# A change to a kernel

A Trainium2 kernel in Tile for eight cores. Each change is traced through the code before it is run; then its result is given, and at the end why.

## The inputs

From the reference program:

~~~python
D_MODEL = 1024
BATCH = 1
SEQ = 512
DEPTH = 1
MLA_HEADS = 8
MLA_Q_RANK = 384
MLA_KV_RANK = 256
MLA_NOPE = 64
MLA_ROPE = 32
MLA_V = 64
ROPE_BASE = 10000.0
DIFF_HEADS = 4
DIFF_D = 64
IN_SPLITS = (MLA_Q_RANK, MLA_KV_RANK, MLA_ROPE,
             2 * DIFF_HEADS * DIFF_D, 2 * DIFF_HEADS * DIFF_D, DIFF_HEADS * 2 * DIFF_D)
IN_WIDTH = sum(IN_SPLITS)
IN_OFFSETS = tuple(int(v) for v in np.cumsum(IN_SPLITS)[:-1])
REL_BUCKETS = 32
REL_MAX_DIST = 128
MEM_LEN = 256
MEM_HEADS = 4
MEM_HEAD_DIM = D_MODEL // MEM_HEADS
D_FF = 2816
Q_BLOCK = 128
ALPHA = (2.0 * DEPTH) ** 0.25
BETA = (8.0 * DEPTH) ** -0.25
LN_EPS = 1e-5
RMS_EPS = 1e-6
kernel_name = "hybrid_mla_diffattn_macaron_deepnorm"
~~~

The reference program's inputs, by name, type and shape, before any split over the cores:

~~~text
x: bfloat16 [1, 512, 1024]
mem: bfloat16 [1, 256, 1024]
rel_bias: bfloat16 [32, 8]
ffn1_w1: bfloat16 [1, 1024, 2816]
ffn1_w3: bfloat16 [1, 1024, 2816]
ffn1_w2: bfloat16 [1, 2816, 1024]
ln1_g: bfloat16 [1, 1024]
ln1_b: bfloat16 [1, 1024]
w_in: bfloat16 [1, 1024, 2208]
q_norm_g: bfloat16 [1, 384]
kv_norm_g: bfloat16 [1, 256]
w_q_b: bfloat16 [1, 384, 768]
w_kv_b: bfloat16 [1, 256, 1024]
lam_q1: bfloat16 [1, 64]
lam_k1: bfloat16 [1, 64]
lam_q2: bfloat16 [1, 64]
lam_k2: bfloat16 [1, 64]
diff_norm_g: bfloat16 [1, 128]
w_gate: bfloat16 [1, 1024, 2048]
b_gate: bfloat16 [1, 2048]
w_up_mla: bfloat16 [1, 512, 1024]
w_up_diff: bfloat16 [1, 512, 1024]
w_o: bfloat16 [1, 1024, 1024]
ln2_g: bfloat16 [1, 1024]
ln2_b: bfloat16 [1, 1024]
mem_w_q: bfloat16 [1, 1024, 1024]
mem_w_kv: bfloat16 [1, 1024, 2048]
mem_w_o: bfloat16 [1, 1024, 1024]
ln3_g: bfloat16 [1, 1024]
ln3_b: bfloat16 [1, 1024]
ffn2_w1: bfloat16 [1, 1024, 2816]
ffn2_w3: bfloat16 [1, 1024, 2816]
ffn2_w2: bfloat16 [1, 2816, 1024]
ln4_g: bfloat16 [1, 1024]
ln4_b: bfloat16 [1, 1024]
~~~

## The kernel

This version passes the check below. Parts that the changes do not touch are left out, as marked.

~~~python
import math
import numpy as np
import concourse.bass as bass
from concourse import mybir
from concourse.replica_groups import get_dma_mask_from_physical, logical_to_physical_core_id
BF = mybir.dt.bfloat16
F16 = mybir.dt.float16
F32 = mybir.dt.float32
ALU = mybir.AluOpType
ACTF = mybir.ActivationFunctionType
AX = mybir.AxisListType
GROUPS = [list(range(8))]
SHARD = ("core_a", "core_b", "hbm")
ALPHA = 2.0 ** 0.25
NEG = -1e30
def input_shard_spec():
    return {
        "rel_bias": (None, SHARD),
        "ffn1_w1": (None, None, SHARD),
        "ffn1_w3": (None, None, SHARD),
        "ffn1_w2": (None, SHARD, None),
        "ffn2_w1": (None, None, SHARD),
# ... lines 23 to 29 left out
def _bucket(n):
    n = np.maximum(n, 0)
    nf = np.maximum(n, 1).astype(np.float32)
    large = 16 + (np.log(nf / np.float32(16)) / np.float32(math.log(128 / 16)) * np.float32(16)).astype(np.int32)
    large = np.minimum(large, 31)
    return np.where(n < 16, n, large)
# ... lines 36 to 38 left out
    same = (p[:, None] % 64 == p[None, :] % 64).astype(np.float32)
# ... lines 40 to 60 left out
def kernel(tc, ins, outs):
# ... lines 62 to 71 left out
    def gate(dmas, after):
        for d in dmas:
            tc.add_manual_dep(d.ins, after.ins.name,
                              mybir.DependencyInfo(mybir.DependencyClass.Sync, mybir.DependencyReason.DATA), reason="prefetch window")
    with (
        tc.sbuf_pool(name="sb", bufs=1) as sb,
        tc.psum_pool(name="ps", bufs=1) as ps,
        tc.tile_pool(name="dr", bufs=1, space=bass.MemoryType.DRAM) as dr,
        tc.manual_schedule(),
    ):
        def st(name, shape, dt, tag=None):
            return sb.tile(shape, dt, name=name, tag=tag or name)
        def pt(name, shape, bank, dt=F32):
            return ps.tile(shape, dt, name=name, tag=f"bank{bank}")
        def kk(j):
            return j // 2 + 4 * (j % 2)
# ... lines 88 to 92 left out
        def ffn_tiles(pfx):
            w13 = st(pfx + "_w13", [128, 8, 2, 352], BF, tag="w13")
            w2 = st(pfx + "_w2", [128, 3, 1024], BF, tag="w2")
            vs = [ins[f"{pfx}_w{i}"][0].rearrange("(k p) f -> p k f", p=128) for i in (1, 3)]
            return w13, w2, vs, ins[pfx + "_w2"][0]
# ... lines 98 to 124 left out
        lamv = st("lamv", [128, 4, 64], BF)
        for i, nm in enumerate(("lam_q1", "lam_k1", "lam_q2", "lam_k2")):
            pool_e.dma_start(out=lamv[:, i, :], in_=ins[nm][0:1, :].broadcast_to([128, 64]))
        mems = st("mems", [128, 2, 1024], BF, tag="wA")
# ... lines 129 to 135 left out
        gdr = dr.tile([1, 640], BF, name="gdr")
        hank = st("hank", [128, 512], BF)
        g0 = gdr[:]
        def bias_table():
            for i in range(2):
                gps = pt(f"gps{i}", [1, 320], 6 + i)
                pe.matmul(gps[:], lhsT=relb[:], rhs=ohb[:, i * 320:(i + 1) * 320], start=True, stop=True)
                dve.tensor_copy(gsb[:, i * 320:(i + 1) * 320], gps[:])
            sp.dma_start(out=gdr[:], in_=gsb[:])
            base_loads()
# ... lines 146 to 156 left out
        def base_loads():
            sp.dma_start(out=xown[0:64, :], in_=x_rows[:, 0:512])
            sp.dma_start(out=xown[64:128, :], in_=x_rows[:, 512:1024])
            for k0 in range(0, 8, 2):
                sp.dma_start(out=winc[:, k0:k0 + 2, :], in_=win_v[:, k0:k0 + 2, 0:672])
            sp.dma_start(out=hank[:], in_=bass.AP(tensor=g0.tensor, offset=g0.offset, ap=[[1, 128], [1, 512]]))
            sp.dma_start(out=rkt[64:128, :], in_=c_rk[bass.ds(pid * 64, 64), :])
            sp.dma_start(out=part[:], in_=c_par[bass.ds(pid, 1), :, :].rearrange("o p t -> (o p) t"))
            sp.dma_start(out=wqk[:, :, 0:64], in_=win_v[:, :, bass.ds(pid * 64 + 672, 64)])
            sp.dma_start(out=wqk[:, :, 64:128], in_=win_v[:, :, bass.ds(pid * 64 + 1184, 64)])
        paced = []
        def bulk(out_ap, in_ap, after=None, pace=True):
            d = sp.dma_start(out=out_ap, in_=in_ap)
            if pace and len(paced) >= 3:
                gate([d], paced[-3])
            if after is not None:
                gate([d], after)
            paced.append(d)
        idb = st("idb", [128, 128], BF)
        dve.tensor_copy(idb[:], sqf[:, 0:128])
# ... lines 177 to 197 left out
        def x_chunk(k):
            tp = pt(f"xtp{k}", [128, 4, 128], 6 + k % 2, BF)
            for t in range(4):
                pe.transpose(tp[:, t, :], xs[:, t, k * 128:(k + 1) * 128], idb[:])
            src = tp[:].rearrange("p t c -> p (t c)")
            if k % 2 == 0:
                dve.tensor_copy(xT[:, k, :], src)
            else:
                act.copy(xT[:, k, :], src)
        LANDED = ((0, 0, 256), (1, 0, 128), (1, 128, 256))
        HB = ((4, 1), (0, 4), (5, 3))
        PIECES = ((0, 256), (256, 128), (384, 128))
        def receivers(nm):
            return [st(f"{nm}rcv{q}", [128, 8, w], BF, tag=f"rcv{q}") for q, (_, w) in enumerate(PIECES)]
        MS = ((0, 128), (128, 128), (256, 96))
        def tails(name, tag):
            t = st(name, [128, 8 * 192 + 256], BF, tag=tag)
            return t[:, 0:1536].rearrange("p (k c) -> p k c", k=8), t[:, 1536:1792]
        def pack(eng, tail, w13, k0):
            k = slice(k0, k0 + 2)
            for o, n, d in ((256, 64, 0), (320, 32, 128)):
                eng.tensor_copy(tail[:, k, d:d + 2 * n].rearrange("p k (i c) -> p k i c", i=2), w13[:, k, :, o:o + n])
        def ffn(rhs, w13, w2, nm, cc, sems, rcv, tail, tail_silu, before=None):
# ... lines 221 to 242 left out
            sl = st(nm + "sl", [128, 3, 512], BF, tag="sl")
            act.activation(sl[64:128, 2, :], hp[2][0][0:64, :], ACTF.Silu)
            rows = [slice(h * 64 + 32, h * 64 + 64) for h in range(2)]
            for h, r in enumerate(rows):
                act.activation(tail_silu[r, :], hp[2][1][h * 64:h * 64 + 32, :], ACTF.Silu)
            dve.tensor_tensor(out=aT[0:64, 2, :], in0=hp[2][0][64:128, :], in1=sl[64:128, 2, :], op=ALU.mult)
            for h, r in enumerate(rows):
                dve.tensor_tensor(out=aT[64:96, 2, h * 256:h * 256 + 256], in0=hp[2][1][r, :], in1=tail_silu[r, :], op=ALU.mult)
            for m in range(2):
                act.activation(sl[:, m, :], hp[m][0][:], ACTF.Silu)
                dve.tensor_tensor(out=aT[:, m, :], in0=hp[m][1][:], in1=sl[:, m, :], op=ALU.mult)
            if before is not None:
                before(8, 0)
            outs_ = []
            for q, (c0, w) in enumerate(PIECES):
                snd = st(f"{nm}snd{q}", [128, 8, w], BF, tag=f"snd{q}")
                per = min(512 // w, 4)
                for g in range(0, 8 // per, 2):
                    ops = [pt(f"{nm}o{q}{g + e}", [128, per, w], (6, 7, 0, 1)[g + e] if q == 0 else ((2, 3), (6, 7))[q - 1][e]) for e in range(2)]
                    for ms in ((0, 2), (1,)):
                        for e, op in enumerate(ops):
                            for s in range(per):
                                t0 = (per * (g + e) + s) * 64
                                for m in ms:
                                    n = MS[m][1]
                                    for h in range(2):
                                        pe.matmul(op[h * 64:(h + 1) * 64, s, :], lhsT=aT[0:n, m, t0:t0 + 64],
                                                  rhs=w2[0:n, m, h * 512 + c0:h * 512 + c0 + w],
                                                  start=m == 0 and s == 0, stop=m == 1, skip_group_check=True)
                    for e, op in enumerate(ops):
                        dst = snd[:, per * (g + e):per * (g + e + 1), :]
                        if e == 0:
                            act.activation(dst, op[:], ACTF.Copy, scale=0.5)
                        else:
                            evac = dve.tensor_scalar(out=dst, in0=op[:], scalar1=0.5, scalar2=None, op0=ALU.mult)
# ... lines 278 to 287 left out
        def keep_warm(n):
            if n:
                wps = pt(f"wps{warm_count[0]}", [128, 512], 0)
                warm_count[0] += 1
                for _ in range(n):
                    pe.matmul(wps[:], lhsT=idb[:], rhs=warm[:], start=True, stop=True)
        def norm(ys, nm, fill=(lambda: None, lambda: None), cols=((0, 0, 256), (1, 0, 256))):
# ... lines 295 to 297 left out
            pe.matmul(sp_[:], lhsT=avg, rhs=epsv[:, 0:2], start=True, stop=False, skip_group_check=True)
            for i, (q, c0, c1) in enumerate(cols):
                dve.bn_stats(out=bs[:, i, :], in_=ys[q][:, c0:c1])
            mv = st(nm + "mv", [128, 2], F32, tag="mv")
# ... lines 302 to 308 left out
            d2 = st(nm + "d2", [128, 1], F32, tag="d2")
            act.activation(d2[:], sp_[:, 0:1], ACTF.Square, bias=mv[:, 0:1], scale=-1.0)
            std = st(nm + "std", [128, 1], F32, tag="std")
            act.activation(std[:], sp_[:, 1:2], ACTF.Sqrt, bias=d2[:], scale=1.0)
            rstd = st(nm + "rstd", [128, 1], F32, tag="rstd")
            def finish():
                dve.reciprocal(out=rstd[:], in_=std[:])
            return mean, rstd, finish
        def table(func):
            wsil = st(f"tab{len(tabs)}", [128, 1], F32, tag="tab")
            tabs.append(0)
            act.activation(wsil[:], ones1[:], func)
        tabs = []
        ones1 = st("ones1", [128, 1], F32)
        pool_e.memset(ones1[:], 1.0)
        def ln_T(ys, nm, gi, bi, fill=None, **kw):
# ... lines 325 to 329 left out
            dve.tensor_scalar(out=xh[:, 0:256], in0=ys[0], scalar1=mean[:], scalar2=rstd[:], op0=ALU.subtract, op1=ALU.mult)
            act.activation(xh[:, 256:512], ys[1], ACTF.Identity, bias=nmr[:], scale=rstd[:])
            tps = [pt(nm + f"tp{i}", [128, n], bank, F16) for i, (n, bank) in enumerate(((256, 7), (128, 6), (64, 3), (64, 2)))]
            hT = st(nm + "hT", [128, 8, 64], F16)
            for b in range(3):
# ... lines 335 to 342 left out
            for j in (4, 7, 5, 6):
# ... lines 344 to 347 left out
                else:
                    op = act.activation(hT[:, j, :], src, ACTF.Identity, bias=o, scale=g)
            hT_ops.append(op)
            if nm != "l1":
                keep_warm(3)
            return hT
        hT_ops = []
        def residual(yt, hT, start=True):
            for q in range(2):
                for b in (2 * q, 2 * q + 1):
                    for a in range(2):
                        for h in range(2):
                            pe.matmul(yt[q][h * 64:(h + 1) * 64, (b % 2) * 128:(b % 2) * 128 + 128],
                                      lhsT=hT[:, 2 * b + h, :], rhs=alh[:, a, :],
                                      start=start and b % 2 == 0 and a == 0, stop=False, skip_group_check=True)
        def reduce8(yt, rcv, pieces=range(len(PIECES)), start=False):
            for q in pieces:
                c0, w = PIECES[q]
                for r in range(8):
                    pe.matmul(yt[c0 // 256][:, c0 % 256:c0 % 256 + w], lhsT=idb[:], rhs=rcv[q][:, r, :], start=start and r == 0 and c0 % 256 == 0, stop=r == 7, skip_group_check=True)
        gT = st("gT", [128, 56], F32)
        bgh = st("bgh", [128, 2], F32)
        dgs = st("dgs", [128, 1], F32)
        lt = st("lt", [128, 2, 64], F32)
        ls = st("ls", [128, 2], F32)
        def side():
            gtp = pt("gtp", [128, 56], 4, BF)
            pe.transpose(gtp[:], gvec[:], idb[0:56, 0:56])
            dve.tensor_copy(gT[:], gtp[:])
            dve.tensor_scalar(out=dgs[:], in0=gT[:, grow["diff_norm_g"]:grow["diff_norm_g"] + 1], scalar1=0.4, scalar2=None, op0=ALU.mult)
            dve.tensor_scalar(out=bgh[:], in0=gT[:, 54:56], scalar1=0.5, scalar2=None, op0=ALU.mult)
            dve.tensor_tensor(out=lt[:, 0, :], in0=lamv[:, 0, :], in1=lamv[:, 1, :], op=ALU.mult)
            dve.tensor_tensor(out=lt[:, 1, :], in0=lamv[:, 2, :], in1=lamv[:, 3, :], op=ALU.mult)
            dve.tensor_reduce(out=ls[:], in_=lt[:], op=ALU.add, axis=AX.X)
        def x_ahead(k, m):
            if (k, m) == (4, 0):
                bias_table()
            if k == 8:
                side()
                return
            if m == (0 if k < 4 else 2):
                for c in ((0, 1) if k == 0 else (k + 1, k + 2) if k in (1, 3, 5) else ()):
                    x_chunk(c)
            if (k, m) in ((0, 0), (2, 0), (3, 1), (4, 2)):
                pack(dve, w13ta, w13a, {0: 0, 2: 2, 3: 4, 4: 6}[k])
# ... lines 393 to 398 left out
        def hAj(j):
            return hA[j // 4][:, :, j % 4, :]
        def send_h(cc, dst, hT, sems):
            for i, (j0, d) in enumerate(dst):
                n = d.shape[2]
                inc = cc.remote_dma_broadcast_einops(d.rearrange("p r j t -> p r (j t)"),
                                                     hT[:, j0:j0 + n, :].rearrange("p j t -> p (j t)"),
                                                     remote_sem=sems[i], repeat="R p f -> S p R f")
                cc.wait_inc(sems[i], inc, acquire=[d])
        with tc.collective(replica_groups=GROUPS, shared_outs=[r[:] for r in rcv1] + [hAt[:], cA[:], kvA[:]], sems=7) as cc:
# ... lines 409 to 418 left out
            def mem_turn(bank, t, k0, n):
                tp = pt(f"mtp{bank}", [128, n, 128], bank, BF)
                for k in range(n):
                    pe.transpose(tp[:, k, :], mems[:, t, (k0 + k) * 128:(k0 + k + 1) * 128], idb[:])
                return mT[:, k0:k0 + n, t * 128:(t + 1) * 128], tp[:]
            mkv = st("mkv", [128, 512], F16)
            le = st("le", [128, 2], F32)
            table(ACTF.Sqrt)
            gate([sp.dma_start(out=wvd[:], in_=win_v[:, :, bass.ds((pid // 2) * 128 + 1696, 128)])], p_sent)
            gate([sp.dma_start(out=wqb[:], in_=ins["w_q_b"][0].rearrange("(k p) f -> p k f", p=128))], p_sent)
            gate([sp.dma_start(out=wkvb[:], in_=ins["w_kv_b"][0].rearrange("(k p) f -> p k f", p=128))], p_sent)
            gate([sp.dma_start(out=rqt[64:128, :], in_=c_rq[:, :])], p_sent)
            wgs = st("wgs", [128, 8, 256], BF)
            gate([sp.dma_start(out=wgs[:], in_=ins["w_gate"][0].rearrange("(k p) f -> p k f", p=128))], p_sent)
            wu = st("wu", [128, 8, 1024], BF, tag="wA")
            wu_v = [ins[nm][0].rearrange("(k p) f -> p k f", p=128) for nm in ("w_up_mla", "w_up_diff")]
            bulk(wu[:, 0, :], wu_v[0][:, 0, :], p_sent, False)
            sq_v = {nm: ins[nm][0].rearrange("(k p) f -> p k f", p=128) for nm in ("w_o", "mem_w_q", "mem_w_o")}
            reduce8(y1, rcv1, (0, 1))
            act.copy(*mem_turn(2, 1, 4, 4))
            reduce8(y1, rcv1, (2,))
            late = [mem_turn(1, 1, 0, 4), mem_turn(0, 0, 0, 8)]
            def mem_evac():
                act.copy(*late[0])
                dve.tensor_copy(*late[1])
            def mem_rest():
                mem_ps.append(mem_values())
            def mem_values():
                mvp = pt("mvp", [128, 2, 128], 1)
                for t in range(2):
                    for k in range(8):
                        pe.matmul(mvp[:, t, :], lhsT=mT[:, k, t * 128:(t + 1) * 128], rhs=wmv[:, k, :], start=k == 0, stop=k == 7)
                return mvp
            mkp_ = []
            def mem_keys(ks):
                if not mkp_:
                    mkp_.append(pt("mkp", [128, 256], 0))
                mkp = mkp_[0]
                for k in ks:
                    pe.matmul(mkp[:], lhsT=wmk[:, k, :], rhs=mT[:, k, :], start=k == 0, stop=k == 7)
            mem_ps = []
            h1T = ln_T(y1, "l1", grow["ln1_g"], grow["ln1_b"], (mem_evac, mem_rest), cols=LANDED)
            mem_keys(range(8))
            act.copy(mkv[:, 256:512], mem_ps[0][:].rearrange("p a b -> p (a b)"))
            act.copy(mkv[:, 0:256], mkp_[0][:])
            send_h(cc, ((0, hA[0]), (4, hA[1])), h1T, cc.sems[3:5])
            for k in (1, 2):
                bulk(wu[:, k, :], wu_v[0][:, k, :], hT_ops[-1], False)
            cpa = pt("cpa", [128, 384], 2)
            cpb = pt("cpb", [128, 384], 3)
            for j in range(8):
                pe.matmul(cpa[0:64, 0:384], lhsT=h1T[:, j, :], rhs=winc[:, kk(j), 0:384], start=j == 0, stop=j == 7)
                pe.matmul(cpb[64:128, 0:288], lhsT=h1T[:, j, :], rhs=winc[:, kk(j), 384:672], start=j == 0, stop=j == 7)
            wq = st("wq", [128, 3, 128], F16)
            wk = st("wk", [128, 2, 128], F16)
            for b in range(3):
                g = gT[:, grow["q_norm_g"] + b:grow["q_norm_g"] + b + 1]
                dve.tensor_scalar(out=wq[:, b, 0:96], in0=wqb[:, b, :], scalar1=g, scalar2=None, op0=ALU.mult)
                dve.tensor_scalar(out=wq[:, b, 96:112], in0=wqb[:, b, 80:96], scalar1=g, scalar2=None, op0=ALU.mult)
                dve.tensor_scalar(out=wq[:, b, 112:128], in0=wqb[:, b, 64:80], scalar1=g, scalar2=None, op0=ALU.mult)
            for b in range(2):
                g = gT[:, grow["kv_norm_g"] + b:grow["kv_norm_g"] + b + 1]
                dve.tensor_scalar(out=wk[:, b, :], in0=wkvb[:, b, :], scalar1=g, scalar2=None, op0=ALU.mult)
            wkm = st("wkm", [128, 2, 128], F16)
            for b in range(2):
                for i in range(2):
                    dve.tensor_scalar(out=wkm[:, b, i * 64:i * 64 + 64], in0=wk[:, b, 64:128], scalar1=part[:, i:i + 1], scalar2=None, op0=ALU.mult)
            scr = st("scr", [128, 384], BF)
            ss = st("ss", [128, 1], F32)
            act.activation(scr[64:128, 0:256], cpb[64:128, 0:256], ACTF.Square, scale=256 ** -0.5, accum_out=ss[64:128, :])
            act.activation(scr[0:64, :], cpa[0:64, :], ACTF.Square, scale=384 ** -0.5, accum_out=ss[0:64, :])
            cstd = st("cstd", [128, 1], F32)
            act.activation(cstd[:], ss[:], ACTF.Sqrt, bias=epsv[:, 2:3], scale=1.0)
            cn = st("cn", [128, 384], F16)
            dve.memset(cn[64:128, 256:320], 0.0)
            kr1 = st("kr1", [128, 32], F32)
            kr2 = st("kr2", [128, 32], F32)
            dve.tensor_tensor(out=kr1[64:128, :], in0=cpb[64:128, 256:288], in1=rkt[64:128, 0:32], op=ALU.mult)
            dve.tensor_tensor(out=kr2[64:128, 0:16], in0=cpb[64:128, 272:288], in1=rkt[64:128, 32:48], op=ALU.mult)
            dve.tensor_tensor(out=kr2[64:128, 16:32], in0=cpb[64:128, 256:272], in1=rkt[64:128, 48:64], op=ALU.mult)
            for i in range(2):
                pool_e.tensor_tensor(out=cn[64:128, 320 + 32 * i:352 + 32 * i], in0=kr1[64:128, :], in1=kr2[64:128, :], op=ALU.add)
            rc = st("rc", [128, 1], F32)
            dve.reciprocal(out=rc[:], in_=cstd[:])
            dve.tensor_scalar(out=cn[0:64, 0:384], in0=cpa[0:64, 0:384], scalar1=rc[0:64, :], scalar2=None, op0=ALU.mult)
            act.activation(cn[64:128, 0:256], cpb[64:128, 0:256], ACTF.Copy, scale=rc[64:128, :])
            act.activation(le[:], ls[:], ACTF.Exp)
            keep_warm(2)
            qps = pt("qps", [128, 512], 6)
            kps = pt("kps", [128, 512], 7)
            def diff_qk(js):
                for j in js:
                    pe.matmul(qps[0:64, :], lhsT=wqk[:, kk(j), 0:64], rhs=hAj(j), start=j == 0, stop=j == 7)
                    pe.matmul(kps[64:128, :], lhsT=wqk[:, kk(j), 64:128], rhs=hAj(j), start=j == 0, stop=j == 7)
            diff_qk(range(0, 5))
            ctp = pt("ctp", [128, 3, 128], 1, F16)
            for b in range(3):
                pe.transpose(ctp[:, b, :], cn[:, b * 128:(b + 1) * 128], idh[:])
            cT = st("cT", [128, 384], F16)
            c_sent = dve.tensor_copy(cT[:], ctp[:].rearrange("p a b -> p (a b)"))
            inc = cc.remote_dma_broadcast_einops(cA[:].rearrange("p r j t -> p r (j t)"), cT[:],
                                                 remote_sem=cc.sems[5], repeat="R p f -> S p R f")
            cc.wait_inc(cc.sems[5], inc, acquire=[cA[:]])
            inc = cc.remote_dma_broadcast_einops(kvA[:], mkv[:], remote_sem=cc.sems[6], repeat="R p f -> S p R f")
            cc.wait_inc(cc.sems[6], inc, acquire=[kvA[:]])
        nlam = st("nlam", [128, 1], F32)
        dve.scalar_tensor_tensor(out=nlam[:], in0=le[:, 1:2], scalar=-0.2, in1=le[:, 0:1], op0=ALU.add, op1=ALU.subtract)
        g4 = st("g4", [128, 2, 512], BF)
        for k in range(3, 8):
            bulk(wu[:, k, :], wu_v[k // 4][:, k % 4, :], c_sent)
        wo = st("wo", [128, 8, 1024], BF, tag="wg0")
        for k in range(5):
            bulk(wo[:, k, :], sq_v["w_o"][:, k, :])
        wmq = st("wmq", [128, 8, 1024], BF, tag="wg1")
        w13b, w2b, vs, v2 = ffn_tiles("ffn2")
        g_sent_ = []
        def load_ffn2():
            for k0 in range(0, 8, 2):
                for i in range(2):
                    bulk(w13b[:, k0:k0 + 2, i, :], vs[i][:, k0:k0 + 2, :], g_sent_[0], False)
        S_BANKS = (4, 5, 0)
        class Unit:
            def __init__(self, n_, nm, i, qT, kT, vv, extra, dst, obank):
                self.idx, self.nm, self.i, self.qT, self.kT, self.vv, self.extra, self.dst, self.obank = n_, nm + str(i), i, qT, kT, vv, extra, dst, obank
                self.n = (i + 1) * 128
            def scores(self):
                i, n = self.i, self.n
                self.s = pt(self.nm + "s", [128, 512], S_BANKS[self.idx % 3])
                pe.matmul(self.s[:, 0:n], lhsT=self.qT[:, i * 128:(i + 1) * 128], rhs=self.kT[:, 0:n], start=True, stop=False, skip_group_check=True)
                self.extra(self.s, i, n)
            def peak(self):
                n = self.n
                self.m = st(self.nm + "nm", [128, 1], F32, tag=f"nm{self.idx % 3}")
                dve.tensor_reduce(out=self.m[:], in_=self.s[:, 0:n], op=ALU.max, axis=AX.X, negate=True)
            def soft(self):
                n = self.n
                self.p = st(self.nm + "p", [128, 512], F16, tag=f"p{self.idx % 3}")
                self.l = st(self.nm + "l", [128, 1], F32, tag=f"l{self.idx % 3}")
                act.activation(self.p[:, 0:n], self.s[:, 0:n], ACTF.Exp, bias=self.m[:], scale=1.0, accum_out=self.l[:])
            def invert(self):
                self.rl = st(self.nm + "rl", [128, 1], F32, tag=f"rl{self.idx % 2}")
                dve.reciprocal(out=self.rl[:], in_=self.l[:])
            def rescale(self):
                self.invert()
                self.spread()
            def spread(self):
                self.dg = st(self.nm + "dg", [128, 128], F16, tag=f"dg{self.idx % 2}")
                dve.tensor_scalar(out=self.dg[:], in0=idh[:], scalar1=self.rl[:], scalar2=None, op0=ALU.mult)
            def turn(self):
                self.tp = pt(self.nm + "tp", [128, 512], 6 + self.idx % 2)
                for b in range(self.i + 1):
                    pe.matmul(self.tp[:, b * 128:(b + 1) * 128], lhsT=self.p[:, b * 128:(b + 1) * 128], rhs=self.dg[:], start=True, stop=True)
            def flip(self):
                self.pT = st(self.nm + "pT", [128, 512], F16, tag=f"pT{self.idx % 2}")
                if self.i == 2 and self.idx >= 4:
                    act.copy(self.pT[:, 0:self.n], self.tp[:, 0:self.n])
                else:
                    dve.tensor_copy(self.pT[:, 0:self.n], self.tp[:, 0:self.n])
            def out(self):
                i = self.i
                op = pt(self.nm + "o", [128, 128], self.obank)
                for b in range(i + 1):
                    pe.matmul(op[:], lhsT=self.vv[:, b, :], rhs=self.pT[:, b * 128:(b + 1) * 128], start=b == 0, stop=b == i)
                o_ops.append(act.copy(self.dst[:, 2 * i:2 * i + 2, :].rearrange("p s t -> p (s t)"), op[:]))
        o_ops = []
        diff_qk(range(5, 8))
        act.copy(dk[0:64, :], kps[64:128, :])
        for c in (slice(384, 512), slice(0, 384)):
            dve.tensor_scalar(out=dq[0:64, c], in0=qps[0:64, c], scalar1=0.125, scalar2=None, op0=ALU.mult)
        vps = pt("vps", [128, 4, 128], 1)
        def values(ts):
            for t in ts:
                for j in range(8):
                    for h in range(2):
                        pe.matmul(vps[h * 64:(h + 1) * 64, t, :], lhsT=hA[j // 4][:, 2 * t + h, j % 4, :], rhs=wvd[:, kk(j), :], start=j == 0, stop=j == 7)
        values((0, 1))
        vD = st("vD", [128, 4, 128], F16)
        oD = st("oD", [128, 8, 64], F16)
        rD = st("rD", [128, 8, 64], F16)
        oM = st("oM", [128, 8, 64], F16)
        rM = st("rM", [128, 8, 64], F16)
        mq = st("mq", [128, 512], F16)
        mk = st("mk", [128, 512], F16)
        vM = st("vM", [128, 4, 128], F16)
        def diff_bias(sp_, i, n):
            pe.matmul(sp_[:, 0:n], lhsT=jb, rhs=hank[:, 512 - n:512], start=False, stop=True, skip_group_check=True)
        def causal(sp_, i, n):
            pe.matmul(sp_[:, i * 128:n], lhsT=idb[:], rhs=mkb, start=False, stop=True, skip_group_check=True)
        def mla_qk():
            pool_e.tensor_copy(mk[64:128, :].rearrange("p (r t) -> p r t", r=8), cA[64:128, :, 5, :])
            U[0].rescale()
            U[0].turn()
            qp = [pt(f"qp{i}", [128, 512], (2, 7)[i]) for i in range(2)]
            for b in range(3):
                for i in range(2):
                    r = slice(64 * i, 64 * i + 64)
                    pe.matmul(qp[i][r, :], lhsT=wq[:, b, r], rhs=cA[:, :, 2 * b, :], start=b == 0, stop=b == 2)
            kp = pt("kp", [128, 512], 3)
            for b in range(2):
                pe.matmul(kp[:], lhsT=wk[:, b, :], rhs=cA[:, :, 2 * b + 1, :], start=b == 0, stop=b == 1)
            return qp, kp
        def mla_v():
            vmp = pt("vmp", [128, 4, 128], 1)
            for t in range(4):
                for b in range(2):
                    for h in range(2):
                        pe.matmul(vmp[h * 64:(h + 1) * 64, t, :], lhsT=cA[:, 2 * t + h, 2 * b + 1, :], rhs=wkm[:, b, :], start=b == 0, stop=b == 1)
            return vmp
        units = [Unit(e, "d", i, dq, dk, vD, diff_bias, oD, 3) for e, i in enumerate((3, 2, 1, 0))]
        units += [Unit(4 + e, "m", i, mq, mk, vM, causal, oM, (1, 2, 1, 2)[e]) for e, i in enumerate((3, 2, 1, 0))]
        od = st("od", [128, 4, 64], F32)
        hBt = st("hB", [128, 4096], F16, tag="winc")
        hB = {}
        for j0, n in HB:
            hB[j0] = hBt[:, j0 * 512:(j0 + n) * 512].rearrange("p (r j t) -> p r j t", r=8, j=n)
        def hBj(j):
            j0 = 0 if j < 4 else 4 if j == 4 else 5
            return hB[j0][:, :, j - j0, :]
        rcv2 = receivers("f2")
        rG = st("rG", [128, 2, 8, 64], F16)
        with tc.collective(replica_groups=GROUPS, shared_outs=[rD[:], rM[:], hBt[:], oA[:], rG[:]] + [r[:] for r in rcv2], sems=13) as cc:
            U = units
            N = len(U)
            for e in range(3):
                U[e].scores()
                if e < 2:
                    U[e].peak()
                    U[e].soft()
            values((2, 3))
            sG = st("sG", [128, 2, 8, 64], F16)
            gps_ = {}
            g_ops = []
            todo = [(g, j) for g in range(2) for j in range(8)]
            def gate_part(n):
                for _ in range(n):
                    g, j = todo.pop(0)
                    if j == 0:
                        gps_[g] = pt(f"gate{g}", [128, 512], 2 + g)
                    pe.matmul(gps_[g][:], lhsT=wgs[:, kk(j), g * 128:(g + 1) * 128], rhs=hAj(j), start=j == 0, stop=j == 7)
                    if j == 7:
                        g_ops.append(act.activation(sG[:, g], gps_[g][:].rearrange("p (r t) -> p r t", r=8), ACTF.Tanh, bias=bgh[:, g:g + 1], scale=0.5))
                    if j == 7 and g == 1:
                        send_gate(1)
            def send_gate(g):
                g_sem = cc.sems[(11, 9)[g]]
                inc = cc.remote_dma_broadcast_einops(rG[:, g], sG[:, g], remote_sem=g_sem, rearrange="R p S f -> S p R f")
                cc.wait_inc(g_sem, inc, acquire=[rG[:, g]])
            qp, kp = mla_qk()
            act.copy(vD[:], vps[:])
            for t in range(N + 1):
                if 0 < t < N - 1:
                    U[t].turn()
                if t + 2 < N:
                    U[t + 2].peak()
                    U[t + 2].soft()
                if t + 1 < N:
                    U[t + 1].invert()
                    if t == N - 2:
                        U[t].flip()
                    U[t + 1].spread()
                if t < N and t != N - 2:
                    U[t].flip()
                if t == 0:
                    dve.tensor_tensor(out=mq[64:128, :], in0=qp[1][64:128, :], in1=rqt[64:128, :], op=ALU.mult)
                    act.activation(mq[0:64, :], qp[0][0:64, :], ACTF.Copy, scale=96 ** -0.5)
                    act.copy(mk[0:64, :], kp[0:64, :])
                if t == 2:
                    act.copy(vM[:], vmp[:])
                if t == N:
                    dve.scalar_tensor_tensor(out=od[:], in0=rD[:, 1::2, :], scalar=nlam[:], in1=rD[:, 0::2, :], op0=ALU.mult, op1=ALU.add)
                if t in (6, 8):
                    gate_part(1)
                if t >= 1:
                    U[t - 1].out()
                if t == N - 2:
                    U[N - 1].turn()
                if t + 3 < N:
                    U[t + 3].scores()
                if t == 1:
                    vmp = mla_v()
                if 1 <= t <= 5:
                    gate_part(2)
                if t >= 1:
                    if t - 1 in (3, 7):
                        r, o, i = (rD, oD, 0) if t - 1 == 3 else (rM, oM, 1)
                        inc = cc.remote_dma_broadcast_einops(r[:], o[:], remote_sem=cc.sems[i], rearrange="R p S f -> S p R f")
                        cc.wait_inc(cc.sems[i], inc, acquire=[r[:]])
                        if i == 0:
                            send_gate(0)
            osq = st("osq", [128, 256], BF)
            act.activation(osq[:], od[:].rearrange("p a b -> p (a b)"), ACTF.Square)
            gate_part(3)
            oss = pt("oss", [128, 2], 0)
            for a in range(2):
                pe.matmul(oss[:, a:a + 1], lhsT=osq[:, a * 128:(a + 1) * 128], rhs=onesd[:, 0:1], start=True, stop=True)
            ors = st("ors", [128, 2], F32)
            ove = st("ove", [128, 2], F32)
            dve.tensor_scalar(out=ove[:], in0=oss[:], scalar1=1e-6, scalar2=None, op0=ALU.add)
            pool_e.tensor_tensor(out=ors[:], in0=ove[:], in1=half[:].broadcast_to([128, 2]), op=ALU.pow)
            gate_part(1)
            g_sent = g_ops[-1]
            g_sent_.append(g_sent)
            for k in (5, 6, 7):
                bulk(wo[:, k, :], sq_v["w_o"][:, k, :], o_ops[-1] if k < 7 else g_sent, False)
            wmo = st("wmo", [128, 8, 1024], BF, tag="wB")
            for w, nm in ((wmq, "mem_w_q"), (wmo, "mem_w_o")):
                for k in range(0, 8, 2):
                    bulk(w[:, k:k + 2, :], sq_v[nm][:, k:k + 2, :], g_sent, False)
            load_ffn2()
            y2 = [pt(f"y2{q}", [128, 256], 4 + q)[:] for q in range(2)]
            residual(y2, h1T)
            omp = st("omp", [128, 4, 64], F16)
            odg = st("odg", [128, 2, 128], F16)
            orb = [pt(f"orb{a}", [128, 128], 2 + a) for a in range(2)]
            odn = st("odn", [128, 4, 64], F16)
            dve.tensor_tensor(out=omp[:], in0=rM[:, 0::2, :], in1=rM[:, 1::2, :], op=ALU.add)
            def diff_norm():
                for a in range(2):
                    dve.tensor_scalar(out=odg[:, a, :], in0=idh[:], scalar1=ors[:, a:a + 1], scalar2=None, op0=ALU.mult)
                    pe.matmul(orb[a][:], lhsT=onesh[:], rhs=odg[:, a, :], start=True, stop=True)
                for a in range(2):
                    dve.scalar_tensor_tensor(out=odn[:, 2 * a:2 * a + 2, :].rearrange("p a b -> p (a b)"), in0=od[:, 2 * a:2 * a + 2, :].rearrange("p a b -> p (a b)"),
                                             scalar=dgs[:], in1=orb[a][:], op0=ALU.mult, op1=ALU.mult)
            def project(yt, zT, w, pairs):
                for j, q in pairs:
                    for h in range(2):
                        pe.matmul(yt[q][h * 64:(h + 1) * 64, :], lhsT=zT[:, j, :],
                                  rhs=w[:, j, h * 512 + q * 256:h * 512 + q * 256 + 256],
                                  start=False, stop=j == 7, skip_group_check=True)
            def up(i, src, q):
                yp = pt(f"up{i}{q}", [128, 4, 64], (6, 1, 7, 0)[2 * i + q])
                for b in range(4):
                    for m in range(q, 8, 2):
                        pe.matmul(yp[:, m // 2, :], lhsT=wu[:, 4 * i + b, m * 128:(m + 1) * 128], rhs=src[:, b, :],
                                  start=b == 0 and m == q, stop=b == 3, skip_group_check=True)
                return yp
            def gated(i, yps, z, q):
                dve.scalar_tensor_tensor(out=z[:, q::2, :], in0=rG[:, q, 4 * i:4 * i + 4, :],
                                         scalar=1.0, in1=yps[:], op0=ALU.add, op1=ALU.mult)
            z0, z = [st(nm, [128, 8, 64], F16) for nm in ("z0", "z1")]
            u0 = [up(0, omp, 0)]
            diff_norm()
            u0.append(up(0, omp, 1))
            u1 = [up(1, odn, q) for q in range(2)]
            for q in range(2):
                gated(0, u0[q], z0, q)
                gated(1, u1[q], z, q)
                s_ = slice(q, 8, 2)
                dve.tensor_tensor(out=z[:, s_, :], in0=z0[:, s_, :], in1=z[:, s_, :], op=ALU.add)
            project(y2, z, wo, [(j, q) for j in (0, 2, 4, 6) for q in range(2)] + [(j, q) for q in range(2) for j in (1, 3, 5, 7)])
            table(ACTF.Sqrt)
            h2T = ln_T(y2, "l2", grow["ln2_g"], grow["ln2_b"])
            table(ACTF.Exp)
            mqT = st("mqT", [128, 8, 64], F16)
            mqp = [pt(f"mqp{g}", [128, 4, 64], 2 + g) for g in range(2)]
            y3 = [pt(f"y3{q}", [128, 256], 4 + q)[:] for q in range(2)]
            mnm = st("mnm", [128, 2], F32)
            mp = st("mp", [128, 2, 256], F16)
            ml = st("ml", [128, 2], F32)
            mrl = st("mrl", [128, 2], F32)
            mpT = st("mpT", [128, 2, 2, 128], F16)
            moT = st("moT", [128, 8, 64], F16)
            dg = [st(f"mdg{a}", [128, 128], F16) for a in range(2)]
            rb = st("mrb", [128, 2, 128], F32, tag="hm")
            for g in range(2):
                for js in (range(0, 4), range(4, 8)):
                    for m in range(4 * g, 4 * g + 4):
                        for j in js:
                            pe.matmul(mqp[g][:, m % 4, :], lhsT=wmq[:, kk(j), m * 128:(m + 1) * 128], rhs=h2T[:, j, :],
                                      start=j == 0 and m % 4 == 0, stop=j == 7, skip_group_check=True)
                dve.tensor_scalar(out=mqT[:, 4 * g:4 * g + 4, :], in0=mqp[g][:], scalar1=1.0 / 16, scalar2=None, op0=ALU.mult)
            for a in range(2):
                msp = pt(f"msp{a}", [128, 256], (1, 0)[a])
                for c in range(2):
                    for h in range(2):
                        m = 2 * (2 * a + h) + c
                        pe.matmul(msp[h * 64:(h + 1) * 64, :], lhsT=mqT[:, m, :], rhs=kvA[:, m, 0:256], start=c == 0, stop=c == 1)
                dve.tensor_reduce(out=mnm[:, a:a + 1], in_=msp[:], op=ALU.max, axis=AX.X, negate=True)
                act.activation(mp[:, a, :], msp[:], ACTF.Exp, bias=mnm[:, a:a + 1], scale=1.0, accum_out=ml[:, a:a + 1])
            for a in range(2):
                mtp = pt(f"mtp_{a}", [128, 2, 128], 2 + a)
                for c in range(2):
                    pe.matmul(mtp[:, c, :], lhsT=mp[:, a, c * 128:(c + 1) * 128], rhs=idh[:], start=True, stop=True)
                act.copy(mpT[:, a, :, :], mtp[:])
                dve.reciprocal(out=mrl[:, a:a + 1], in_=ml[:, a:a + 1])
                dve.tensor_scalar(out=dg[a][:], in0=idh[:], scalar1=mrl[:, a:a + 1], scalar2=None, op0=ALU.mult)
                if a == 0:
                    residual(y3, h2T)
                mrp = pt(f"mrp{a}", [128, 128], (1, 0)[a])
                pe.matmul(mrp[:], lhsT=onesh[:], rhs=dg[a][:], start=True, stop=True)
                act.copy(rb[:, a, :], mrp[:])
            for a in range(2):
                mop = pt(f"mop{a}", [128, 4, 64], 6 + a)
                for m in range(4 * a, 4 * a + 4):
                    hd = m // 2
                    for c in range(2):
                        pe.matmul(mop[:, m % 4, :], lhsT=kvA[:, m, 256 + c * 128:256 + (c + 1) * 128],
                                  rhs=mpT[:, a, c, (hd % 2) * 64:(hd % 2) * 64 + 64], start=c == 0, stop=c == 1)
                dve.tensor_tensor(out=moT[:, 4 * a:4 * a + 4, :].rearrange("p (h c) t -> p h c t", c=2), in0=mop[:].rearrange("p (h c) t -> p h c t", c=2),
                                  in1=rb[:, a, :].rearrange("p (h o t) -> p h o t", h=2, o=1).broadcast_to([128, 2, 2, 64]), op=ALU.mult)
            project(y3, moT, wmo, [(j, q) for j in range(4) for q in range(2)] + [(j, q) for q in range(2) for j in range(4, 8)])
            table(ACTF.Sqrt)
            h3T = ln_T(y3, "l3", grow["ln3_g"], grow["ln3_b"])
            bulk(w2b[:, 0:2, :], v2[0:256, :].rearrange("(k p) d -> p k d", p=128), hT_ops[-1], False)
            bulk(w2b[0:96, 2, :], v2[256:352, :], hT_ops[-1], False)
            for i, nm in enumerate(("ln4_g", "ln4_b")):
                for h in range(2):
                    bulk(g4[h * 64:(h + 1) * 64, i, :], ins[nm][0:1, h * 512:(h + 1) * 512].broadcast_to([64, 512]), hT_ops[-1], False)
            table(ACTF.Silu)
            w13t, tl2 = tails("w13t", "wA")
            for k0 in (0, 2, 4):
                pack(pool_e, w13t, w13b, k0)
            send_h(cc, [(j0, hB[j0]) for j0, _ in HB], h3T, cc.sems[2:4] + cc.sems[10:11])
            pack(pool_e, w13t, w13b, 6)
            keep_warm(2)
            ffn(hBj, w13b, w2b, "f2", cc, cc.sems[4:7], rcv2, tail=w13t, tail_silu=tl2)
            table(ACTF.Sqrt)
            y4 = [pt("y40", [128, 256], 4)[:], pt("y41", [128, 128], 5)[:], pt("y42", [128, 128], 1)[:]]
            xo = st("xo", [128, 512], F32)
            xo3 = st("xo3", [128, 512], BF)
            def gather4(q, start):
                for r in range(8):
                    pe.matmul(y4[q], lhsT=idb[:], rhs=rcv2[q][:, r, :], start=start and r == 0, stop=r == 7, skip_group_check=True)
            gather4(0, True)
            gather4(1, True)
            for b in range(4):
                for a in range(2):
                    for h in range(2):
                        d = y4[max(b - 1, 0)][h * 64:(h + 1) * 64, (128 if b == 1 else 0):(256 if b == 1 else 128)]
                        pe.matmul(d, lhsT=h3T[:, 2 * b + h, :], rhs=alh[:, a, :], start=b == 3 and a == 0, stop=False, skip_group_check=True)
            gather4(2, False)
            mean, rstd, finish = norm(y4, "l4", cols=((0, 0, 256), (1, 0, 128), (2, 0, 128)))
            o_parts = []
            for i, (o, n) in enumerate(((0, 256), (256, 128), (384, 128))):
                s = slice(o, o + n)
                dve.scalar_tensor_tensor(out=xo[:, s], in0=y4[i], scalar=mean[:], in1=g4[:, 0, s], op0=ALU.subtract, op1=ALU.mult)
                if i == 0:
                    finish()
                dve.scalar_tensor_tensor(out=xo3[:, s], in0=xo[:, s], scalar=rstd[:], in1=g4[:, 1, s], op0=ALU.mult, op1=ALU.add)
                if i != 1:
                    o_parts.append((oA[:, i // 2], xo3[:, 128 * i:128 * i + 256], cc.sems[(7, 12, 8)[i]]))
            for arm in tc.SwitchCoreId([mybir.EngineType.Pool]):
                me = arm.logical % 8
                cores = [logical_to_physical_core_id(arm.logical - me + r, arm.node_id_4, trn_type="TRN2") for r in range(8)]
                masks = [get_dma_mask_from_physical(c, cores[0]) for c in cores]
                for dst, src, sem in o_parts if me else ():
                    cc.remote_dma(dst[:, me, :], src, remote_sem=sem, pid=cores[0] % 8, routing_id=arm.pa.rid, dma_engine_mask=masks[me])
                if me == 0:
                    for dst, src, sem in o_parts:
                        cc.wait_inc(sem, sum(bin(k).count("1") for k in masks[1:]), acquire=[dst])
        ov = out[0].rearrange("(r t) (h q c) -> h q t r c", r=8, h=2, q=2)
        for q, h, eng in ((0, 0, sp), (0, 1, sp), (1, 0, sp), (1, 1, act)):
            o = h * 512 + q * 256
            eng.dma_start(out=out[0, 0:64, o:o + 256], in_=xo3[h * 64:h * 64 + 64, q * 256:q * 256 + 256])
        for q in range(2):
            for h, eng in enumerate((sp, act)):
                eng.dma_start(out=ov[h, q][:, 1:8, :], in_=oA[h * 64:h * 64 + 64, q, 1:8, :])
~~~

## The check

Each version is built for the chip and then run in the instruction-level simulator with its race detector on. The run must end, and the outputs must be finite and agree with the reference within bounds. A version can fail by a data race, a semaphore race, a deadlock, NaN or inf, wrong values, a read of memory that it has not written, or a refusal by the build. The simulator fills memory that was never written with NaN and refuses most reads of bytes that still belong to an earlier tile. Tile gives a tile its slot at its first write; tiles of one tag take their slots in the order in which the code first writes them, while other ready work may be reordered; a deadlock over slots is found when the kernel is built.

## Change 1, to the kernel above

~~~diff
--- before.py
+++ after.py
@@ -625,7 +625,7 @@
                         pe.matmul(vmp[h * 64:(h + 1) * 64, t, :], lhsT=cA[:, 2 * t + h, 2 * b + 1, :], rhs=wkm[:, b, :], start=b == 0, stop=b == 1)
             return vmp
         units = [Unit(e, "d", i, dq, dk, vD, diff_bias, oD, 3) for e, i in enumerate((3, 2, 1, 0))]
-        units += [Unit(4 + e, "m", i, mq, mk, vM, causal, oM, (1, 2, 1, 2)[e]) for e, i in enumerate((3, 2, 1, 0))]
+        units += [Unit(4 + e, "m", i, mq, mk, vM, causal, oM, (1, 0, 1, 0)[e]) for e, i in enumerate((3, 2, 1, 0))]
         od = st("od", [128, 4, 64], F32)
         hBt = st("hB", [128, 4096], F16, tag="winc")
         hB = {}
@@ -656,9 +656,13 @@
                         gps_[g] = pt(f"gate{g}", [128, 512], 2 + g)
                     pe.matmul(gps_[g][:], lhsT=wgs[:, kk(j), g * 128:(g + 1) * 128], rhs=hAj(j), start=j == 0, stop=j == 7)
                     if j == 7:
-                        g_ops.append(act.activation(sG[:, g], gps_[g][:].rearrange("p (r t) -> p r t", r=8), ACTF.Tanh, bias=bgh[:, g:g + 1], scale=0.5))
-                    if j == 7 and g == 1:
-                        send_gate(1)
+                        gates_done.append(g)
+            gates_done = []
+            def gate_out():
+                for g in gates_done:
+                    g_ops.append(act.activation(sG[:, g], gps_[g][:].rearrange("p (r t) -> p r t", r=8), ACTF.Tanh, bias=bgh[:, g:g + 1], scale=0.5))
+                    send_gate(g)
+                gates_done.clear()
             def send_gate(g):
                 g_sem = cc.sems[(11, 9)[g]]
                 inc = cc.remote_dma_broadcast_einops(rG[:, g], sG[:, g], remote_sem=g_sem, rearrange="R p S f -> S p R f")
@@ -696,17 +700,16 @@
                     U[t + 3].scores()
                 if t == 1:
                     vmp = mla_v()
-                if 1 <= t <= 5:
+                if 2 <= t <= 5:
                     gate_part(2)
                 if t >= 1:
                     if t - 1 in (3, 7):
                         r, o, i = (rD, oD, 0) if t - 1 == 3 else (rM, oM, 1)
                         inc = cc.remote_dma_broadcast_einops(r[:], o[:], remote_sem=cc.sems[i], rearrange="R p S f -> S p R f")
                         cc.wait_inc(cc.sems[i], inc, acquire=[r[:]])
-                        if i == 0:
-                            send_gate(0)
             osq = st("osq", [128, 256], BF)
             act.activation(osq[:], od[:].rearrange("p a b -> p (a b)"), ACTF.Square)
+            gate_out()
             gate_part(3)
             oss = pt("oss", [128, 2], 0)
             for a in range(2):
@@ -715,7 +718,8 @@
             ove = st("ove", [128, 2], F32)
             dve.tensor_scalar(out=ove[:], in0=oss[:], scalar1=1e-6, scalar2=None, op0=ALU.add)
             pool_e.tensor_tensor(out=ors[:], in0=ove[:], in1=half[:].broadcast_to([128, 2]), op=ALU.pow)
-            gate_part(1)
+            gate_part(3)
+            gate_out()
             g_sent = g_ops[-1]
             g_sent_.append(g_sent)
             for k in (5, 6, 7):
~~~

### Trace

1. The hunks in order.
 - `units +=`: `obank` of units 4..7 goes from banks (1, 2, 1, 2) to (1, 0, 1, 0).
 - `gate_part`: at j == 7 it no longer issues the Tanh or `send_gate(1)` but appends g to `gates_done`. A new `gate_out` issues the Tanh into `sG[:, g]`, appends to `g_ops` and calls `send_gate(g)` (sems 11 and 9).
 - Loop: `gate_part(2)` runs at t = 2..5 rather than 1..5, and `send_gate(0)` after the `rD` send goes. `gate_out()` is added after `osq`.
 - Tail: the last `gate_part(1)` becomes `gate_part(3)` followed by `gate_out()`.

2. Names. `gates_done = []` stands after the body of `gate_part`, and `send_gate` after that of `gate_out`. Both are closure variables looked up at the call. The first `gate_part` call is at t = 2, after `gates_done` and both functions are bound. In `gate_out`, g is local, and `gates_done.clear()` follows the loop, so the list is not altered while it is walked.

3. Does the matmul count still come to 16? The list `todo` holds (0,0)..(0,7),(1,0)..(1,7).
 - t = 2: g0 j 0,1. t = 3: j 2,3. t = 4: j 4,5. t = 5: j 6,7, and 0 enters `gates_done`.
 - t = 6: g1 j 0. t = 8: g1 j 1.
 - After `osq`: `gate_out` handles [0]; `gate_part(3)` gives g1 j 2,3,4.
 - Tail: `gate_part(3)` gives j 5,6,7, and 1 enters the list; `gate_out` handles [1].
 The sum is 8 + 1 + 1 + 3 + 3 = 16, with no pop from an empty list. Each g is emitted once, and `g_ops` is [g0, g1], so `g_sent = g_ops[-1]` is again the g1 Tanh.

4. Bank 2, a single slot because `bufs=1`. In code order its tiles are `qp0`, `gate0`, `orb0`. `qp0` is read by `act.activation(mq[0:64, :], qp[0][0:64, :]...)` at t = 0; `gate0` is first written at t = 2. `gate0` now lives until the first `gate_out`, past the places where units 5 and 7 used to write bank 2 (t = 6 and t = 8). Would a tile on bank 2 be written before that Tanh in code? Units 5 and 7 now use bank 0, so none is. `orb[0]` is first written in `diff_norm`, well after `gate_out`. The retargeted `obank` is what keeps a slot cycle out here.

5. Bank 3. Order: `kp` (read at t = 0), outputs of units 0..3 at t = 1..4, `gate1` from t = 6, `orb1`. Unit 3's `op` is read by `act.copy(self.dst...)` inside `out` at t = 4. That read depends only on earlier PE work, so `gate1` at t = 6 can obtain the slot. It frees at the second `gate_out`, before `diff_norm` writes `orb[1]`.

6. Bank 0, the new user. Scores go by `S_BANKS[idx % 3]`: units 2 and 5 are on bank 0.
 - Unit 2's scores are written before the loop, with `peak` and `soft` at t = 0.
 - Unit 5's scores are written at t = 2 (t + 3 = 5), with `peak` and `soft` at t = 3.
 - Unit 5's output: `U[t - 1].out()` at t = 6. The bank's previous tile is unit 5's own scores; could `out` clash with them? The output needs `pT`, which needs `tp`, which needs `p` from `soft`, so the scores are already read.
 - Unit 7's output at t = 8, after unit 5's copy to `oM`.
 - `oss` after the loop, behind unit 7's `act.copy`; then `up1` with q = 1 at (6, 1, 7, 0)[3] = 0, after `ove` reads `oss`.
 Each tile's readers precede the next tile's first write in the code. No scores of another unit land between: units 6 and 7 score into banks 4 and 5. The order is acyclic.

7. Bank 1: `vps` is read by `act.copy(vD[:], vps[:])` before t = 0, `vmp` is written at t = 1 and read at t = 2, unit 4's output is at t = 5, unit 6's at t = 7, and `up0` with q = 1 comes later. These are unmoved.

8. Accumulation bits. The Trainium skill's page on PSUM says that a first matmul clears bits over its whole bank on the quadrants it writes, so another group open in that bank on those quadrants would lose its sum. The `oM` output groups on bank 0 start at b == 0 and stop at b == i with no other live tile in that bank. `gate0` and `gate1` interleave with other matmuls, but each owns its bank for its whole span, so no foreign start reaches them.

9. Could the later Tanh close a cycle across engines or cores? ACT order at the end is unit 7's copy, `osq` Square, Tanh g0. `osq` waits for `od`, which waits for `rD` from all cores. Every core sends `rD` at t = 4 after unit 3's copy, and nothing up to there needs `rD`, `rM` or `rG`. So `od` completes, and Tanh g0 needs only PE work from t = 5. PE goes on with g1 j 2..4, then `oss`, which needs `osq`. DVE forms `ove`, Pool `ors`, and PE issues j 5..7 without depending on `ors`. The last Tanh follows. No line waits on a later one.

10. Order of sends. It was `rD`, `rG[:, 0]`, `rM`, `rG[:, 1]`; it becomes `rD`, `rM`, `rG[:, 0]`, `rG[:, 1]`, the same on every core because nothing here is core dependent. Do two sends share a semaphore? `rD` uses 0, `rM` 1, gates 11 and 9; `h3T` uses 2, 3, 10; `ffn` takes 4..6 and the output 7, 12, 8. Each wait has its own increments, and `sems=13` covers index 12.

11. Is `rG` consumed only after its wait? `gated` reads `rG[:, q, ...]` after `diff_norm` and `up`, behind both `cc.wait_inc(g_sem, inc, acquire=[rG[:, g]])` calls in code. Neither half of `rG` is read earlier in the printed lines. `sG[:, 0]` and `sG[:, 1]` are each written once and sent right after, so no source is overwritten in flight.

12. Operands. The Tanh keeps its shape: `gps_[g]` [128, 512] seen as [128, 8, 64] into `sG[:, g]`, bias `bgh`. ACT may read PSUM. The `obank` tile [128, 128] F32 is 512 bytes, within a 2 KiB bank. No SBUF tile is added.

13. Loads hung on the moved operations. `bulk` for `wo` k = 5, 6 waits on `o_ops[-1]`, for k = 7 on `g_sent`, and `load_ffn2` on `g_sent_[0]`, the final gate Tanh. All gate matmuls reading `wgs` and `hA` precede that Tanh in PE order, as the accumulation into `gate1` requires. The overlay of `wmo` on `wB` involves left-out lines, but the final gate matmul remains at the same point before these loads.

14. Weighing: counts, bank chains, semaphores and the cross-core order all close. The riskiest new access is unit 5's output into bank 0, where its own scores lay; it is closed by the `soft` → `turn` → `flip` → `out` dependency. The longer life of `gate0` in bank 2 is closed by units 5 and 7 having left that bank. A pass is forecast.

Verdict before the run: it passes the check (chance of passing: 95 in 100).

### Result

The version passed the check.

## Why change 1 passed

A near version deadlocked:

~~~text
concourse.bass_interp.DeadlockException: Deadlock detected!
Tile m2o_1075 (needed by I-1076, InstMatmult from kernel.py::581) is waiting for a slot of tag 'bank2' of pool 'ps' (bufs=1); all of that tag's slots are held by gate0_990.
If the tiles on a line above must be live at the same time, raise bufs= for their tag or give some of them another tag.
Core 0, ins I-1077, InstMatmult from kernel.py::581 deadlocked waiting for instruction I-1076, InstMatmult from kernel.py::581 to start in instruction I-1077
Core 0, ins I-1078, InstMatmult from kernel.py::581 deadlocked waiting for instruction I-1077, InstMatmult from kernel.py::581 to start in instruction I-1078
[cut]
~~~

From that version to this one:

~~~diff
--- before.py
+++ after.py
@@ -626,5 +626,5 @@
             return vmp
         units = [Unit(e, "d", i, dq, dk, vD, diff_bias, oD, 3) for e, i in enumerate((3, 2, 1, 0))]
-        units += [Unit(4 + e, "m", i, mq, mk, vM, causal, oM, (1, 2, 1, 2)[e]) for e, i in enumerate((3, 2, 1, 0))]
+        units += [Unit(4 + e, "m", i, mq, mk, vM, causal, oM, (1, 0, 1, 0)[e]) for e, i in enumerate((3, 2, 1, 0))]
         od = st("od", [128, 4, 64], F32)
         hBt = st("hB", [128, 4096], F16, tag="winc")
@@ -661,6 +661,6 @@
             def gate_out():
                 for g in gates_done:
-                        g_ops.append(act.activation(sG[:, g], gps_[g][:].rearrange("p (r t) -> p r t", r=8), ACTF.Tanh, bias=bgh[:, g:g + 1], scale=0.5))
-                        send_gate(g)
+                    g_ops.append(act.activation(sG[:, g], gps_[g][:].rearrange("p (r t) -> p r t", r=8), ACTF.Tanh, bias=bgh[:, g:g + 1], scale=0.5))
+                    send_gate(g)
                 gates_done.clear()
             def send_gate(g):
~~~

The easiest place to break is bank 2. `gate0` is first written at t = 2, is completed at t = 5, and is now read only by the Tanh in the first `gate_out()`, after the loop and after `osq`. The pool has `bufs=1`, so another bank 2 tile first written in between must wait for that Tanh, and deadlocks if ACT has to pass work that needs this tile before it reaches the Tanh. The line that keeps it right is `(1, 0, 1, 0)[e]`: the outputs of units 5 and 7 go to bank 0. There, unit 5's scores are already read by `soft` before its own `out`, and unit 7's output follows unit 5's copy.

The near version kept `(1, 2, 1, 2)`. Its message says `m2o_1075`, unit 5's output, waits for tag 'bank2', "all of that tag's slots are held by gate0_990". That output is issued at t = 6; later matmuls queue behind it (I-1077 waits for I-1076). The freeing Tanh follows unit 5's copy to `oM` on ACT, and that copy needs the stuck matmul, so the cycle closes.

The passing kernel had `(1, 2, 1, 2)` safely, because its `gate_part` ran from t = 1 and issued that Tanh at j == 7, t = 4, ahead of unit 5's output. The deciding rule, one slot per tag held until the last reader, comes from the code's `bufs=1` and the message.

On a chip. No chip run of this version is shown, and a pass in the simulator leaves that open.

The trace in hindsight. Step 4 decided it: it names bank 2, the longer life of `gate0`, and units 5 and 7 at t = 6 and t = 8, and says the retargeted `obank` "is what keeps a slot cycle out here". The near version's message confirms this for unit 5; for unit 7 it stays likely, as no run got that far. Recounting gives 8 + 1 + 1 + 3 + 3 = 16 gate matmuls, and bank 0 in the order of step 6. The result settles steps 6 and 9: in the build and the simulator the bank 0 chain and the late Tanh close no cycle. Step 13 rested partly on left-out lines for `wB`, and says so.

To carry over. When a change delays the last read of a PSUM tile in a one-slot tag, list every tile of that tag first written between the old and the new place of the read, and check whether the new read sits, on its engine's queue, behind work that needs one of those tiles.
